# A change to a kernel

A Trainium2 kernel in Tile. Each change is traced through the code before it is run; then its result is given, and at the end why.

## The inputs

From the reference program:

~~~python
D_MODEL = 1024
BATCH = 1
SEQ = 512
DEPTH = 2
MIX_WIDTH = D_MODEL
ATTN_WIDTH = MIX_WIDTH // 2
SSM_WIDTH = MIX_WIDTH - ATTN_WIDTH
DIFF_HEAD_DIM = 64
DIFF_V_DIM = 2 * DIFF_HEAD_DIM
DIFF_N_HEADS = ATTN_WIDTH // DIFF_V_DIM
QK_WIDTH = DIFF_N_HEADS * 2 * DIFF_HEAD_DIM
V_WIDTH = DIFF_N_HEADS * DIFF_V_DIM
Q_BLOCK = 128
ROPE_THETA = 10000.0
SSM_GROUP = 16
SSM_N_GROUPS = SSM_WIDTH // SSM_GROUP
SSM_STATE = 64
DT_MIN = 0.001
DT_MAX = 0.1
IN_WIDTH = 2 * QK_WIDTH + V_WIDTH + SSM_WIDTH
D_FF = 4 * D_MODEL
ALPHA = (2.0 * DEPTH) ** 0.25
BETA = (8.0 * DEPTH) ** -0.25
LN_EPS = 1e-5
RMS_EPS = 1e-5
kernel_name = "hybrid_diffattn_s5_deepnorm"
_drawn_inputs = setup_inputs
def setup_inputs(seed: int = 0) -> dict:
    key = jax.random.key(seed)
    ks = jax.random.split(key, 24)
    f32 = jnp.float32
    nrm = lambda k, shape, s: jax.random.normal(k, shape, f32) * s
    G, P, C = SSM_N_GROUPS, SSM_STATE, SSM_GROUP
    n_idx = jnp.arange(P, dtype=f32)
    return {
        "x": nrm(ks[0], (BATCH, SEQ, D_MODEL), 1.0),
        "w_in": nrm(ks[1], (DEPTH, D_MODEL, IN_WIDTH), D_MODEL ** -0.5),
        "w_out": nrm(ks[2], (DEPTH, MIX_WIDTH, D_MODEL), BETA * MIX_WIDTH ** -0.5),
        "lam_qk": nrm(ks[3], (DEPTH, 4, DIFF_HEAD_DIM), 0.1),
        "subln_g": 1.0 + nrm(ks[4], (DEPTH, DIFF_V_DIM), 0.02),
        "ssm_lam_re": -0.5 + nrm(ks[5], (DEPTH, G, P), 0.01),
        "ssm_lam_im": jnp.pi * n_idx + nrm(ks[6], (DEPTH, G, P), 0.01),
        "ssm_log_dt": jax.random.uniform(ks[7], (DEPTH, G), f32, math.log(DT_MIN), math.log(DT_MAX)),
        "ssm_b_re": nrm(ks[8], (DEPTH, G, P, C), (2.0 * C) ** -0.5),
        "ssm_b_im": nrm(ks[9], (DEPTH, G, P, C), (2.0 * C) ** -0.5),
        "ssm_c_re": nrm(ks[10], (DEPTH, G, C, P), 2.0 ** -0.5),
        "ssm_c_im": nrm(ks[11], (DEPTH, G, C, P), 2.0 ** -0.5),
        "ssm_d": nrm(ks[12], (DEPTH, G, C), 1.0),
        "glu_w": nrm(ks[13], (DEPTH, SSM_WIDTH, SSM_WIDTH), SSM_WIDTH ** -0.5),
        "glu_b": nrm(ks[14], (DEPTH, SSM_WIDTH), 0.01),
        "ln1_g": 1.0 + nrm(ks[15], (DEPTH, D_MODEL), 0.02),
        "ln1_b": nrm(ks[16], (DEPTH, D_MODEL), 0.02),
        "w_ff1": nrm(ks[17], (DEPTH, D_MODEL, D_FF), D_MODEL ** -0.5),
        "w_ff2": nrm(ks[18], (DEPTH, D_FF, D_MODEL), BETA * D_FF ** -0.5),
        "ln2_g": 1.0 + nrm(ks[19], (DEPTH, D_MODEL), 0.02),
        "ln2_b": nrm(ks[20], (DEPTH, D_MODEL), 0.02),
    }
def setup_inputs(seed=0):
    import zlib
    import numpy as np
    out = dict(_drawn_inputs(seed))
    spreads = {}
    factors = {'lam_qk': 5.349,
     'subln_g': 8.0,
     'ssm_lam_re': 200.0,
     'glu_b': 200.0,
     'ssm_lam_im': 37.08,
     'ssm_log_dt': 41.936,
     'ssm_b_re': 49.84,
     'ssm_b_im': 49.368,
     'ssm_c_re': 50.584,
     'ssm_c_im': 50.048,
     'glu_w': 2.767}
    for name, (base, spread) in spreads.items():
        noise = np.random.default_rng([zlib.crc32(name.encode()), seed]).standard_normal(out[name].shape)
        drawn = base * np.exp(spread * noise) if base else spread * noise
        out[name] = __import__('jax').numpy.asarray(drawn.astype(out[name].dtype))
    for name, factor in factors.items():
        out[name] = (out[name] * factor).astype(out[name].dtype)
    return out
~~~

## The kernel

This version passes the check below. Parts that the changes do not touch are left out, as marked.

~~~python
import math
from contextlib import ExitStack, nullcontext
import numpy as np
import concourse.bass as bass
import concourse.tile as tile
from concourse import mybir
from concourse._compat import with_exitstack
F32 = mybir.dt.float32
F32R = mybir.dt.float32r
BF16 = mybir.dt.bfloat16
AF = mybir.ActivationFunctionType
ALU = mybir.AluOpType
AX = mybir.AxisListType
P = 128
D = 1024
SEQ = 512
L = 2
NH = 4
NB = SEQ // P
KD = D // P
T = 4
NP_ = 16
SC = 16
EPS = 1e-5
ALPHA = (2.0 * L) ** 0.25
MAGIC = 12582912.0
INV2PI = 0.15915494309189535
C1 = 6.28125
C2 = 0.0019340515136718750
C3 = 2 * math.pi - C1 - C2
SQ2PI = math.sqrt(2.0 / math.pi)
@with_exitstack
def trunk(ctx, tc, x, xt, w_qkv, w_u, w_glu, w_out, w_ff1, w_ff2, lam_qk, subln, lam_s, bc_s, d_s, glu_b,
          ln, cst, out, dbg=None):
    nc = tc.nc
    PE, V, A, G = nc.tensor, nc.vector, nc.scalar, nc.gpsimd
    PS = bass.MemoryType.PSUM
    const = ctx.enter_context(tc.tile_pool(name="const", bufs=1))
# ... lines 39 to 78 stand in the diff
    V.tensor_copy(maskb, cs[:, 128:256])
    mhalf = const.tile([P, NB], F32, name="mhalf")
    V.memset(mhalf, -0.5)
    xTh = big.tile([P, KD, SEQ], F32R, name="xTh")
    xTl = big.tile([P, KD, SEQ], F32R, name="xTl")
    mix = {}
    for c in range(4):
        raw = wp.tile([P, D], F32, tag="raw", name="raw", bufs=3)
        nc.sync.dma_start(out=raw, in_=xt[:, c * D:(c + 1) * D])
        r = raw.rearrange("p (k s) -> p k s", k=2)
        A.copy(xTh[:, 2 * c:2 * c + 2, :], r)
        V.tensor_tensor(xTl[:, 2 * c:2 * c + 2, :], r, xTh[:, 2 * c:2 * c + 2, :].bitcast(F32), op=ALU.subtract)
    def xblk(b):
        s = slice(b * P, (b + 1) * P)
        return [(xTh[:, k, s], xTl[:, k, s]) for k in range(KD)]
    NL = L * NP_
    sctx = ExitStack()
    st0 = sctx.enter_context(tc.tile_pool(name="st0", bufs=1))
    lqt = st0.tile([P, L, 2, 2, 64], F32, name="lqt")
    nc.sync.dma_start(out=lqt.rearrange("p a b c d -> p (a b c d)"), in_=lam_qk.partition_broadcast(P))
    lqp = st0.tile([P, L, 2, 64], F32, tag="lqp", name="lqp", bufs=1)
    V.tensor_tensor(lqp, lqt[:, :, :, 0, :], lqt[:, :, :, 1, :], op=ALU.mult)
    lqs = const.tile([P, L, 2], F32, name="lqs")
    V.tensor_reduce(out=lqs, in_=lqp, axis=AX.X, op=ALU.add)
    lqe = const.tile([P, L, 2], F32, name="lqe")
    A.activation(lqe, lqs, AF.Exp)
    nlam = const.tile([P, L], F32, name="nlam")
    V.tensor_tensor(nlam, lqe[:, :, 1], lqe[:, :, 0], op=ALU.subtract)
    gsub = const.tile([P, L], F32, name="gsub")
    nc.sync.dma_start(out=gsub, in_=subln)
    for l in range(L):
        li = 0.8 - 0.6 * math.exp(-0.3 * l)
        V.tensor_scalar(nlam[:, l:l + 1], nlam[:, l:l + 1], -li, None, op0=ALU.add)
        V.tensor_scalar(gsub[:, l:l + 1], gsub[:, l:l + 1], 1.0 - li, None, op0=ALU.mult)
    hb = const.tile([P, L, NB], F32, name="hb")
    nc.sync.dma_start(out=hb.rearrange("p a b -> p (a b)"), in_=glu_b)
    V.tensor_scalar(hb, hb, 0.5, None, op0=ALU.mult)
    dsk = const.tile([P, NL], F32, name="dsk")
    nc.sync.dma_start(out=dsk, in_=d_s)
    sm = const.tile([P, 3, NL], F32, name="sm")
    nc.sync.dma_start(out=sm.rearrange("p a b -> p (a b)"), in_=lam_s)
    cnt = [0]
    def t32():
        cnt[0] += 1
        return st0.tile([P, NL], F32, tag=f"sp{cnt[0]}", name=f"sp{cnt[0]}", bufs=1)
    def tt(a, b, op, o=None):
        if o is None:
            o = t32()
        V.tensor_tensor(o, a, b, op=op)
        return o
    def stt(a, s, b, op0, op1, o=None):
        if o is None:
            o = t32()
        V.scalar_tensor_tensor(out=o, in0=a, scalar=s, in1=b, op0=op0, op1=op1)
        return o
    def ts(a, s1, op0, s2=None, op1=None, o=None):
        if o is None:
            o = t32()
        if s2 is None:
            V.tensor_scalar(o, a, s1, None, op0=op0)
        else:
            V.tensor_scalar(o, a, s1, s2, op0=op0, op1=op1)
        return o
    def act(a, f, scale=1.0, o=None):
        if o is None:
            o = t32()
        A.activation(o, a, f, scale=scale)
        return o
    lre, lim = sm[:, 0, :], sm[:, 1, :]
    MU, AD, SU = ALU.mult, ALU.add, ALU.subtract
    dt = act(sm[:, 2, :], AF.Exp)
    xx = tt(lre, dt, MU)
    yy = tt(lim, dt, MU)
    ex = act(xx, AF.Exp)
    r4 = const.tile([P, NL], F32, name="r4")
    act(xx, AF.Exp, scale=4.0, o=r4)
    th = act(xx, AF.Tanh, scale=0.5)
    em1 = stt(ex, 1.0, th, AD, MU)
    kk = ts(yy, INV2PI, MU)
    kk = ts(kk, MAGIC, AD)
    kk = ts(kk, -MAGIC, AD)
    rr = stt(kk, -C1, yy, MU, AD)
    rr = stt(kk, -C2, rr, MU, AD)
    rr = stt(kk, -C3, rr, MU, AD)
    sh = act(rr, AF.Sin, scale=0.5)
    sq = act(rr, AF.Sin, scale=0.25)
    cm1 = stt(sh, -2.0, sh, MU, MU)
    cr = ts(cm1, 1.0, AD)
    chh = stt(sq, -2.0, sq, MU, MU)
    chh = ts(chh, 1.0, AD)
    sr = stt(sh, 2.0, chh, MU, MU)
    apr = const.tile([P, NL, T + 1], F32, name="apr")
    api = const.tile([P, NL, T + 1], F32, name="api")
    agr = const.tile([P, NL, T], F32, name="agr")
    agi = const.tile([P, NL, T], F32, name="agi")
# ... lines 174 to 177 left out
    for j in range(2, T + 1):
        p1 = tt(apr[:, :, j - 1], apr[:, :, 1], MU)
        p2 = tt(api[:, :, j - 1], api[:, :, 1], MU)
        tt(p1, p2, SU, apr[:, :, j])
        p1 = tt(apr[:, :, j - 1], api[:, :, 1], MU)
        p2 = tt(api[:, :, j - 1], apr[:, :, 1], MU)
        tt(p1, p2, AD, api[:, :, j])
    for j in range(T):
        V.tensor_copy(agr[:, :, j], apr[:, :, T - 1 - j])
        V.tensor_copy(agi[:, :, j], api[:, :, T - 1 - j])
    mre = tt(em1, cr, MU)
    mre = tt(mre, cm1, AD)
# ... lines 190 to 192 left out
    den = tt(d1, d2, AD)
    inv = t32()
    V.reciprocal(inv, den)
    n1 = tt(mre, lre, MU)
    n2 = tt(mim, lim, MU)
    n1 = tt(n1, n2, AD)
    cfr = const.tile([P, NL], F32, name="cfr")
    cfi = const.tile([P, NL], F32, name="cfi")
# ... lines 201 to 203 left out
    n1 = tt(n1, n2, SU)
    tt(n1, inv, MU, cfi)
    NBS, NST = 8, 16
    bsc = const.tile([P, NL, NBS], F32, name="bsc")
    bss = const.tile([P, NL, NBS], F32, name="bss")
    stc = const.tile([P, NL, NST], F32, name="stc")
    sts = const.tile([P, NL, NST], F32, name="sts")
    def dbl(c, s):
        c2 = stt(s, -2.0, s, MU, MU)
        c2 = ts(c2, 1.0, AD)
        s2 = stt(s, 2.0, c, MU, MU)
        return c2, s2
    ec, es = dbl(cr, sr)
    ec, es = dbl(ec, es)
    for (tc_, ts_, n) in ((bsc, bss, NBS), (stc, sts, NST)):
        V.memset(tc_[:, :, 0:1], 1.0)
        V.memset(ts_[:, :, 0:1], 0.0)
        m = 1
        while m < n:
            w = [P, NL, m]
            ecb = ec.unsqueeze(2).to_broadcast(w)
            esb = es.unsqueeze(2).to_broadcast(w)
            q = [st0.tile([P, NL, NBS], F32, tag=f"q{i}", name=f"q{i}", bufs=1)[:, :, :m] for i in range(4)]
            tt(tc_[:, :, :m], ecb, MU, q[0])
            tt(ts_[:, :, :m], esb, MU, q[1])
            tt(tc_[:, :, :m], esb, MU, q[2])
            tt(ts_[:, :, :m], ecb, MU, q[3])
            tt(q[0], q[1], SU, tc_[:, :, m:2 * m])
            tt(q[2], q[3], AD, ts_[:, :, m:2 * m])
            ec, es = dbl(ec, es)
            m *= 2
    sctx.close()
    sb = ctx.enter_context(tc.tile_pool(name="sb", bufs=2))
    sets = []
    gx = big.tile([P, 2, 4, P], F32, name="gx")
    G.memset(gx, 0.0)
    for i in range(2):
        hx = big.tile([P, 2, 4, P], F32, name=f"hx{i}")
        mx = big.tile([P, 4, P], F32, name=f"mx{i}")
        for t_ in (hx, mx):
            G.memset(t_, 0.0)
        sets.append((hx, mx))
    bb = {}
    def ssm_layer_params(l):
        w = [P, NP_, SC]
        bt = slot().rearrange("p (r a c) -> p r a c", r=2, a=NP_)
        nc.sync.dma_start(out=bt.rearrange("p r a c -> p (r a c)"), in_=bc_s[l, :, 0:512])
        ct = const.tile([P, 2, NP_, SC], F32, tag="ct", name="ct", bufs=1)
        nc.sync.dma_start(out=ct.rearrange("p r a c -> p (r a c)"), in_=bc_s[l, :, 512:1024])
        bbt = const.tile([P, 2, NP_, SC], F32, tag="bbt", name="bbt", bufs=1)
        ls = slice(l * NP_, (l + 1) * NP_)
        cr_ = cfr[:, ls].unsqueeze(2).to_broadcast(w)
        ci_ = cfi[:, ls].unsqueeze(2).to_broadcast(w)
        q = slot().rearrange("p (r a c) -> p r a c", r=2, a=NP_)
        tt(bt[:, 0], cr_, MU, q[:, 0])
        tt(bt[:, 1], ci_, MU, q[:, 1])
        tt(q[:, 0], q[:, 1], SU, bbt[:, 0])
        tt(bt[:, 0], ci_, MU, q[:, 0])
        tt(bt[:, 1], cr_, MU, q[:, 1])
        tt(q[:, 0], q[:, 1], AD, bbt[:, 1])
        ts(ct[:, 1], -1.0, MU, o=ct[:, 1])
        bb[l] = (bbt[:, 0], bbt[:, 1], ct[:, 0], ct[:, 1])
    pars = {}
    def ssm_pars(l, qd):
        br, bi, c_re, c_in = bb[l]
        hx, mx = sets[qd % 2]
        psl = slice(qd * 4, qd * 4 + 4)
        al = slice(l * NP_ + qd * 4, l * NP_ + qd * 4 + 4)
        w = [P, 4, T, SC]
        def cmul(vr, vi, pr, pi, dst, opr, opi):
            vr = vr[:, psl].unsqueeze(2).to_broadcast(w)
            vi = vi[:, psl].unsqueeze(2).to_broadcast(w)
            pr = pr.unsqueeze(3).to_broadcast(w)
            pi = pi.unsqueeze(3).to_broadcast(w)
            q = []
            for i in range(2):
                q_ = slot().rearrange("p (r a t c) -> p r a t c", r=2, a=4, t=T)
                q += [q_[:, 0], q_[:, 1]]
            tt(vr, pr, MU, q[0])
            tt(vi, pi, MU, q[1])
            tt(vr, pi, MU, q[2])
# ... lines 285 to 317 stand in the diff
        b_s = bss[:, al].unsqueeze(2).to_broadcast(w2)
        s_c = stc[:, al].unsqueeze(3).to_broadcast(w2)
        s_s = sts[:, al].unsqueeze(3).to_broadcast(w2)
        q = slot().rearrange("p (a s b) -> p a s b", a=4, s=NST)
        tv = [t_.rearrange("p a (s b) -> p a s b", s=NST) for t_ in tab]
        tt(b_c, s_c, MU, tv[0])
        tt(b_s, s_s, MU, q)
        tt(tv[0], q, SU, tv[0])
        tt(b_c, s_s, MU, tv[1])
        tt(b_s, s_c, MU, q)
# ... lines 328 to 428 stand in the diff
        tpf = tp.rearrange("p a b -> p (a b)")
        mh, ml = slot(F32R), slot(F32R)
# ... lines 431 to 452 stand in the diff
            for j in range(4):
# ... lines 454 to 460 stand in the diff
        a1, a2 = sw(), sw()
        tt(c_, zr, MU, a1)
        tt(s_, zi, MU, a2)
        tt(a1[:, :, 0:P - 1], a2[:, :, 0:P - 1], SU, xr[:, :, 1:P])
        a3, a4 = sw(), sw()
# ... lines 466 to 517 stand in the diff
        V.bn_aggr(mv, st)
        ve = sb.tile([P, 1], F32, tag="ve", name="ve", bufs=2)
        ts(mv[:, 1:2], EPS, AD, o=ve)
        rt = sb.tile([P, 1], F32, tag="rt", name="rt", bufs=2)
        G.tensor_tensor(rt, ve, mhalf[:, 0:1], op=ALU.pow)
        for i in range(2):
            xh_ = xb[i]
            V.scalar_tensor_tensor(out=xh_, in0=xh_, scalar=mv[:, 0:1], in1=gb[i], op0=SU, op1=MU)
            V.scalar_tensor_tensor(out=xh_, in0=xh_, scalar=rt, in1=gb[2 + i], op0=MU, op1=AD)
            if which == 1:
                dst = out if last else xs[l + 1]
                nc.sync.dma_start(out=dst[b * P:(b + 1) * P, i * 512:(i + 1) * 512], in_=xh_)
        if last:
            return
        for i in range(2):
            tp = ps.tile([P, 4, P], F32, tag="t", name="tp", bufs=2)
            for j in range(4):
                k = 4 * i + j
                PE.transpose(tp[:, j, :], xb[i][:, j * P:(j + 1) * P], ident)
            hs = xTh[:, 4 * i:4 * i + 4, b * P:(b + 1) * P]
            ls_ = xTl[:, 4 * i:4 * i + 4, b * P:(b + 1) * P]
            A.copy(hs, tp)
            V.tensor_tensor(ls_, tp, hs.bitcast(F32), op=SU)
# ... lines 541 to 556 stand in the diff
                evac(half, b, acc)
                if half == 1 and fin is not None:
# ... lines 559 to 581 stand in the diff
        gb1 = ln_gb(l, 0)
        def evac1(half, b, acc):
            xh_ = xbs[b][half]
            stt(xh_, ALPHA, acc, MU, AD, xh_)
            V.bn_stats(sts_[b][:, half, :], xh_)
        nat(mix, lambda half, c: w_out[l, half, c], KORD, evac1, lambda b: lnorm(l, 0, b, xbs[b], sts_[b], gb1))
        gb2 = None
# ... lines 589 to 601 stand in the diff
                A.copy(hT[tI][0], r_)
# ... lines 603 to 608 stand in the diff
                    stt(xh_, ALPHA, acc, MU, AD, xh_)
                else:
                    tt(xh_, acc, AD, xh_)
                if q == 3:
                    V.bn_stats(sts_[b][:, half, :], xh_)
# ... lines 614 to 630 stand in the diff
    o = {}
    x = a["x"].reshape(512, 1024)
    o["x"] = x
    o["xt"] = x.T.reshape(8, 128, 512).transpose(1, 0, 2).reshape(128, 4096)
    w = a["w_in"].reshape(L, 4, 2, 128, 2048)
    q, k, v, u = (w[..., j * 512:(j + 1) * 512].reshape(L, 4, 2, 128, 4, 128) for j in range(4))
    qkv = np.stack([q, k, v], axis=5)
    o["w_qkv"] = qkv.transpose(0, 4, 1, 3, 2, 5, 6).reshape(L, 4, 4, 128, 768)
    o["w_u"] = a["w_in"][:, :, 1536:].reshape(L, 8, 128, 4, 128).transpose(0, 3, 2, 1, 4).reshape(L, 4, 128, 1024)
    g = a["glu_w"].reshape(L, 4, 128, 2, 2, 128)
    o["w_glu"] = g.transpose(0, 3, 2, 4, 1, 5).reshape(L, 2, 128, 1024)
    o["w_out"] = a["w_out"].reshape(L, 4, 2, 128, 2, 512).transpose(0, 4, 1, 3, 2, 5).reshape(L, 2, 4, 128, 1024)
    o["w_ff1"] = a["w_ff1"].reshape(L, 8, 128, 32, 128).transpose(0, 3, 2, 1, 4).reshape(L, 32, 128, 1024)
    o["w_ff2"] = (a["w_ff2"].reshape(L, 4, 4, 2, 128, 2, 512).transpose(0, 1, 5, 2, 4, 3, 6)
                  .reshape(L, 4, 2, 4, 128, 1024))
    o["lam_qk"] = a["lam_qk"].reshape(L * 4 * 64)
    o["subln"] = a["subln_g"].T
    def gp(z):
        return z.reshape(L, 16, 2, 64).transpose(2, 3, 0, 1).reshape(128, L * 16)
    ld = np.broadcast_to(a["ssm_log_dt"][:, :, None], (L, 32, 64))
    o["lam_s"] = np.concatenate([gp(a["ssm_lam_re"]), gp(a["ssm_lam_im"]), gp(ld)], axis=1)
    def bl(z):
        return z.reshape(L, 16, 2, 64, 16).transpose(0, 2, 3, 1, 4).reshape(L, 128, 256)
# ... lines 654 to 660 stand in the diff
                        np.concatenate([a["ln2_g"], a["ln2_b"]], axis=1)], axis=1)
    o["cst"] = _consts()
    return {k: np.ascontiguousarray(v) for k, v in o.items()}
_ORDER = ["x", "xt", "w_qkv", "w_u", "w_glu", "w_out", "w_ff1", "w_ff2", "lam_qk", "subln", "lam_s", "bc_s", "d_s",
          "glu_b", "ln", "cst"]
def kernel(**inputs):
    import concourse.bacc as bacc
    from concourse.bass_utils import run_bass_kernel_spmd
    nc = bacc.Bacc("TRN2", target_bir_lowering=False, num_devices=1)
    lay = _layout(inputs)
    arrays, args = {}, []
    for n in _ORDER:
        a = lay[n]
        arrays[f"in_{n}_dram"] = a
        args.append(nc.dram_tensor(f"in_{n}_dram", a.shape, mybir.dt.from_np(a.dtype), kind="ExternalInput").ap())
    o = nc.dram_tensor("out_0_dram", (512, 1024), F32, kind="ExternalOutput").ap()
    with tile.TileContext(nc) as tc:
        trunk(tc, *args, o)
    r = run_bass_kernel_spmd(nc, [arrays], core_ids=[0])
    return r.results[0]["out_0_dram"].reshape(1, 512, 1024)
~~~

## The check

Each version is built for the chip and then run in the instruction-level simulator with its race detector on. The run must end, and the outputs must be finite and agree with the reference within bounds. A version can fail by a data race, a semaphore race, a deadlock, NaN or inf, wrong values, a read of memory that it has not written, or a refusal by the build. The simulator fills memory that was never written with NaN and refuses most reads of bytes that still belong to an earlier tile. Tile gives a tile its slot at its first write; tiles of one tag take their slots in the order in which the code first writes them, while other ready work may be reordered; a deadlock over slots is found when the kernel is built.

## Change 1, to the kernel above

~~~diff
--- before.py
+++ after.py
@@ -39,40 +39,36 @@
     big = ctx.enter_context(tc.tile_pool(name="big", bufs=1))
     wp = ctx.enter_context(tc.tile_pool(name="wp", bufs=1))
     ps = ctx.enter_context(tc.tile_pool(name="ps", bufs=1, space=PS))
-    WB = 10
-    SLOTS = 44
-    def slot(dt=F32):
-        return sb.tile([P, 512], dt, tag="slot", name="slot", bufs=SLOTS)
+    WB = 5
+    BUFS = {"slot": 25, "xq": 8, "at": 5, "rt": 2, "u": 4}
+    def slot(dt=F32, tag="slot"):
+        return sb.tile([P, 512], dt, tag=tag, name=tag, bufs=BUFS[tag])
     def v4(t_):
         return t_.rearrange("p (a b) -> p a b", a=4)
     def early(n):
         return tc.high_priority(offset=n)
-    def wsplit(src, n, width, k):
+    def wsplit(src, width, k):
         with early(1200):
             raw = wp.tile([P, D], F32, tag="raw", name="raw", bufs=3)
-            nc.sync.dma_start(out=raw[:, :n * width], in_=src)
-        res = []
-        for i in range(n):
-            with early(500):
-                hi = wp.tile([P, 512], F32R, tag="whi", name="whi", bufs=WB)
-                lo = wp.tile([P, 512], F32R, tag="wlo", name="wlo", bufs=WB)
-                r = raw[:, i * width:(i + 1) * width]
-                A.copy(hi[:, :width], r)
-                V.tensor_tensor(lo[:, :width], r, hi[:, :width].bitcast(F32), op=ALU.subtract)
-            for j in range(k):
-                s = slice(j * (width // k), (j + 1) * (width // k))
-                res.append((hi[:, s], lo[:, s]))
-        return res
+            nc.sync.dma_start(out=raw[:, :width], in_=src)
+        with early(500):
+            hi = wp.tile([P, D], F32R, tag="whi", name="whi", bufs=WB)
+            lo = wp.tile([P, D], F32R, tag="wlo", name="wlo", bufs=WB)
+            A.copy(hi[:, :width], raw[:, :width])
+            V.tensor_tensor(lo[:, :width], raw[:, :width], hi[:, :width].bitcast(F32), op=ALU.subtract)
+        n = width // k
+        return [(hi[:, j * n:(j + 1) * n], lo[:, j * n:(j + 1) * n]) for j in range(k)]
     def mm3(o, a, b, first, last):
         PE.matmul(o, a[0], b[0], start=first, stop=False)
         PE.matmul(o, a[0], b[1], start=False, stop=False)
         PE.matmul(o, a[1], b[0], start=False, stop=last)
-    cs = const.tile([P, 528], F32, name="cs")
+    cs = const.tile([P, 720], F32, name="cs")
     nc.sync.dma_start(out=cs, in_=cst)
     ident = cs[:, 0:128]
-    mask16 = cs[:, 256:272]
+    mask32 = cs[:, 656:688]
+    gmask = cs[:, 688:720]
     rc = cs[:, 272:400].rearrange("p (b d) -> p b d", b=NB)
-    rs = cs[:, 400:528].rearrange("p (b d) -> p b d", b=NB)
+    rs = cs[:, 400:656].rearrange("p (b h d) -> p b h d", b=NB, h=2)
     identb = const.tile([P, P], BF16, name="identb")
     maskb = const.tile([P, P], BF16, name="maskb")
     V.tensor_copy(identb, ident)
@@ -285,33 +281,35 @@
             tt(vi, pr, MU, q[3])
             for g2 in range(2):
                 s = slice(g2 * 64, g2 * 64 + 64)
-                o = dst[s, :, :, s].rearrange("p r a (t c) -> p r a t c", t=T)
-                V.tensor_tensor(o[:, 0], q[0][s], q[1][s], op=opr)
-                V.tensor_tensor(o[:, 1], q[3][s], q[2][s], op=opi)
+                o = dst[s].rearrange("p r a (t g c) -> p r a t g c", t=T, g=2)
+                V.tensor_tensor(o[:, 0, :, :, g2, :], q[0][s], q[1][s], op=opr)
+                V.tensor_tensor(o[:, 1, :, :, g2, :], q[3][s], q[2][s], op=opi)
         cmul(br, bi, agr[:, al], agi[:, al], gx, SU, AD)
         cmul(c_re, c_in, apr[:, al, 1:], api[:, al, 1:], hx, AD, SU)
         gt = []
         for r in range(2):
-            tp = ps.tile([P, 4, P], F32, tag="t", name="tp", bufs=2)
+            tp = s5ps()
             for j in range(4):
                 PE.transpose(tp[:, j, :], gx[:, r, j, :], ident)
             gt.append(v4(slot()))
             A.copy(gt[r], tp)
-        kp = ps.tile([P, 4, P], F32, tag="t", name="kp", bufs=2)
+        kp = s5ps()
         for j in range(4):
             o = kp[:, 0, j * SC:(j + 1) * SC]
             PE.matmul(o, gx[:, 0, j, :], c_re[:, qd * 4 + j, :], start=True, stop=False)
             PE.matmul(o, gx[:, 1, j, :], c_in[:, qd * 4 + j, :], start=False, stop=True)
-        dm = sb.tile([P, 4, SC], F32, tag="dm", name="dm", bufs=1)
-        wd = [P, 4, SC]
-        tt(dsk[:, al].unsqueeze(2).to_broadcast(wd), mask16.unsqueeze(1).to_broadcast(wd), MU, dm)
-        ks = sb.tile([P, 4, SC], F32, tag="ks", name="ks", bufs=2)
-        tt(kp[:, 0, 0:64].rearrange("p (a c) -> p a c", a=4), dm, AD, ks)
-        for g2 in range(2):
-            for t in range(T):
-                n = (t + 1) * SC
-                nc.sync.dma_start(out=mx[g2 * 64:g2 * 64 + n, :, g2 * 64 + t * SC:g2 * 64 + (t + 1) * SC],
-                                  in_=ks[g2 * 64 + (T - 1 - t) * SC:g2 * 64 + 64])
+        wd = [P, 4, 2, SC]
+        dm = sb.tile([P, 4, 2 * SC], F32, tag="dm", name="dm", bufs=1)
+        tt(dsk[:, al].unsqueeze(2).to_broadcast([P, 4, 2 * SC]), mask32.unsqueeze(1).to_broadcast([P, 4, 2 * SC]), MU, dm)
+        m3 = mx[:, :, 96:128]
+        V.tensor_tensor(m3.rearrange("p a (g c) -> p a g c", g=2),
+                        kp[:, 0, 0:64].rearrange("p (a c) -> p a c", a=4).unsqueeze(2).to_broadcast(wd),
+                        gmask.rearrange("p (g c) -> p g c", g=2).unsqueeze(1).to_broadcast(wd), op=MU)
+        tt(m3, dm, AD, m3)
+        for t in range(T - 1):
+            for r in range(t + 1):
+                A.copy(mx[r * 32:(r + 1) * 32, :, t * 32:(t + 1) * 32],
+                       mx[(r + 3 - t) * 32:(r + 4 - t) * 32, :, 96:128])
         tab = [v4(slot()) for r in range(2)]
         w2 = [P, 4, NST, NBS]
         b_c = bsc[:, al].unsqueeze(2).to_broadcast(w2)
@@ -328,101 +326,103 @@
         tt(tv[1], q, AD, tv[1])
         pars[l, qd] = (gt, hx, mx, tab)
     qk_t, v_t = {}, {}
-    def qkv(l, h):
+    def qkv_w(l, h):
         w = []
         for c in range(4):
-            w += wsplit(w_qkv[l, h, c], 2, 384, 1)
-        v = v4(slot())
-        qT, kT = slot(), slot()
-        for b in range(NB):
-            acc = ps.tile([P, 512], F32, tag="acc", name="acc", bufs=3)
-            xb_ = xblk(b)
-            for k in range(KD):
-                mm3(acc[:, :384], xb_[k], w[k], k == 0, k == KD - 1)
-            A.copy(v[:, b, :], acc[:, 256:384])
-            wr = [P, 8, 32]
-            src = acc[:, 0:256].rearrange("p (g r) -> p g r", r=32)
-            srv = acc[:, 0:256].rearrange("p (g h r) -> p g h r", h=2, r=32)
-            rt_ = slot()
-            t1 = rt_[:, 0:256].rearrange("p (g r) -> p g r", r=32)
-            t2 = rt_[:, 256:512].rearrange("p (g h r) -> p g h r", h=2, r=32)
-            cb = rc[:, b, :].unsqueeze(1).to_broadcast(wr)
-            sbb = rs[:, b, :].unsqueeze(1).to_broadcast([P, 4, 32])
-            V.tensor_tensor(t1, src, cb, op=MU)
-            V.tensor_tensor(t2[:, :, 0, :], srv[:, :, 1, :], sbb, op=MU)
-            V.tensor_tensor(t2[:, :, 1, :], srv[:, :, 0, :], sbb, op=MU)
-            t1v = t1.rearrange("p (g h) r -> p g h r", h=2)
-            V.tensor_tensor(t1v[:, :, 0, :], t1v[:, :, 0, :], t2[:, :, 0, :], op=SU)
-            V.tensor_tensor(t1v[:, :, 1, :], t1v[:, :, 1, :], t2[:, :, 1, :], op=AD)
-            tp = ps.tile([P, 4, P], F32, tag="t", name="tp", bufs=2)
-            for i, o in ((0, qT), (1, kT)):
-                PE.transpose(tp[:, i, :], rt_[:, i * P:(i + 1) * P], ident)
-                A.copy(o[:, b * P:(b + 1) * P], tp[:, i, :])
-        qk_t[l, h] = (qT, kT)
-        v_t[l, h] = v
+            w += wsplit(w_qkv[l, h, c], 768, 2)
+        v = v4(slot(tag="xq"))
+        qT, kT = slot(tag="xq"), slot(tag="xq")
+        qk_t[l, h] = (qT, kT, v, w)
+    def qkv_b(l, h, b):
+        if b == 0:
+            qkv_w(l, h)
+        qT, kT, v, w = qk_t[l, h]
+        acc = ps.tile([P, 512], F32, tag="acc", name="acc", bufs=2)
+        xb_ = xblk(b)
+        for k in range(KD):
+            mm3(acc[:, :384], xb_[k], w[k], k == 0, k == KD - 1)
+        rt_ = slot(tag="rt")
+        A.copy(rt_[:, 0:256], acc[:, 0:256])
+        A.copy(v[:, b, :], acc[:, 256:384])
+        t1 = rt_[:, 0:256].rearrange("p (g r) -> p g r", r=32)
+        src = rt_[:, 0:256].rearrange("p (g h r) -> p g h r", h=2, r=32)
+        t2 = rt_[:, 256:512].rearrange("p (g h r) -> p g h r", h=2, r=32)
+        cb = rc[:, b, :].unsqueeze(1).to_broadcast([P, 8, 32])
+        for i in range(2):
+            V.tensor_tensor(t2[:, :, i, :], src[:, :, 1 - i, :], rs[:, b, i, :].unsqueeze(1).to_broadcast([P, 4, 32]),
+                            op=MU)
+        V.tensor_tensor(t1, t1, cb, op=MU)
+        V.tensor_tensor(rt_[:, 0:256], rt_[:, 0:256], rt_[:, 256:512], op=AD)
+        tp = ps.tile([P, 4, P], F32, tag="t", name="tp", bufs=2)
+        for i in range(2):
+            PE.transpose(tp[:, i, :], rt_[:, i * P:(i + 1) * P], ident)
+        A.activation(qT[:, b * P:(b + 1) * P], tp[:, 0, :], AF.Copy, scale=0.125)
+        A.copy(kT[:, b * P:(b + 1) * P], tp[:, 1, :])
     u_t = {}
-    def uproj(l, cts):
-        for ct in cts:
-            w = wsplit(w_u[l, ct], 2, 512, 4)
-            acc = ps.tile([P, 512], F32, tag="acc", name="acc", bufs=3)
-            for k in range(KD):
-                mm3(acc, w[k], (xTh[:, k, :], xTl[:, k, :]), k == 0, k == KD - 1)
-            ut = v4(slot())
-            A.copy(ut, acc.rearrange("p (n t) -> p t n", t=T))
-            u = v4(slot())
-            for j in range(4):
-                for g2 in range(2):
-                    s0 = (2 * j + g2) * SC
-                    for t in range(T):
-                        nc.sync.dma_start(out=u[g2 * 64 + t * SC:g2 * 64 + (t + 1) * SC, j, :],
-                                          in_=ut[s0:s0 + SC, t, :])
-            u_t[l, ct] = u
-    def attn(l, h):
-        qT, kT = qk_t.pop((l, h))
-        v = v_t.pop((l, h))
-        o = ps.tile([P, NB, P], F32, tag="o", name="o", bufs=1)
-        r1 = sb.tile([P, NB], F32, tag="r1s", name="r1s", bufs=2)
-        ss = sb.tile([P, NB], F32, tag="ss", name="ss", bufs=2)
-        for b in range(NB):
-            n = (b + 1) * P
-            sc = ps.tile([P, 2, 512], F32, tag="sc", name="sc", bufs=1)
-            for m in range(2):
-                r = slice(64 * m, 64 * m + 64)
-                PE.matmul(sc[:, m, :n], qT[r, b * P:n], kT[r, :n], start=True, stop=False)
-                PE.matmul(sc[:, m, b * P:n], identb, maskb, start=False, stop=True)
-            mxx = sb.tile([P, 2], F32, tag="mxx", name="mxx", bufs=2)
-            V.tensor_reduce(out=mxx, in_=sc[:, :, :n], axis=AX.X, op=ALU.max)
-            nm = sb.tile([P, 2], F32, tag="nm", name="nm", bufs=2)
-            V.tensor_scalar(nm, mxx, -0.125, None, op0=MU)
-            pr = [slot(), slot()]
-            sm_ = sb.tile([P, 2], F32, tag="smx", name="smx", bufs=2)
-            for m in range(2):
-                A.activation(pr[m][:, :n], sc[:, m, :n], AF.Exp, bias=nm[:, m:m + 1], scale=0.125,
-                             accum_out=sm_[:, m:m + 1])
-            ri = sb.tile([P, 2], F32, tag="ri", name="ri", bufs=2)
-            V.reciprocal(ri, sm_)
-            kap = sb.tile([P, 1], F32, tag="kap", name="kap", bufs=2)
-            stt(sm_[:, 0:1], nlam[:, l:l + 1], ri[:, 1:2], MU, MU, kap)
-            V.tensor_copy(r1[:, b:b + 1], ri[:, 0:1])
-            a = pr[0]
-            stt(pr[1][:, :n], kap, pr[0][:, :n], MU, AD, a[:, :n])
-            at = ps.tile([P, 4, P], F32, tag="t", name="at", bufs=2)
-            for j in range(b + 1):
-                PE.transpose(at[:, j, :], a[:, j * P:(j + 1) * P], ident)
-            ats = v4(slot())
-            A.copy(ats[:, :b + 1, :], at[:, :b + 1, :])
-            for j in range(b + 1):
-                PE.matmul(o[:, b, :], ats[:, j, :], v[:, j, :], start=(j == 0), stop=(j == b))
-            jk = sb.tile([P, P], F32, tag="jk", name="jk", bufs=1)
-            A.activation(jk, o[:, b, :], AF.Square, accum_out=ss[:, b:b + 1])
+    def uproj(l, ct):
+        w = wsplit(w_u[l, ct], 1024, 8)
+        acc = ps.tile([P, 512], F32, tag="acc", name="acc", bufs=2)
+        for k in range(KD):
+            mm3(acc, w[k], (xTh[:, k, :], xTl[:, k, :]), k == 0, k == KD - 1)
+        u = v4(slot(tag="u"))
+        av = acc.rearrange("p (n t) -> p t n", t=T)
+        for j in range(4):
+            for t in range(T):
+                A.copy(u[t * 32:(t + 1) * 32, j, :], av[j * 32:(j + 1) * 32, t, :])
+        u_t[l, ct] = u
+    at_t = {}
+    def attn_u(l, h, b):
+        qT, kT, v, _ = qk_t[l, h]
+        if b == 0:
+            at_t[l, h] = (v4(slot(tag="at")), sb.tile([P, NB, 2], F32, tag="ri", name="ri", bufs=2),
+                          sb.tile([P, NB], F32, tag="ss", name="ss", bufs=2))
+        on, ri, ss = at_t[l, h]
+        n = (b + 1) * P
+        if b < 2:
+            sc = ps.tile([P, 2, 256], F32, tag="sc", name="sc", bufs=2)
+            scm = [sc[:, 0, :], sc[:, 1, :]]
+        else:
+            scm = [ps.tile([P, 512], F32, tag="sc", name="sc", bufs=2) for m in range(2)]
+        nm = sb.tile([P, 2], F32, tag="nm", name="nm", bufs=2)
+        for m in range(2):
+            r = slice(64 * m, 64 * m + 64)
+            PE.matmul(scm[m][:, :n], qT[r, b * P:n], kT[r, :n], start=True, stop=False)
+            PE.matmul(scm[m][:, b * P:n], identb, maskb, start=False, stop=True)
+            if b >= 2:
+                V.tensor_reduce(out=nm[:, m:m + 1], in_=scm[m][:, :n], axis=AX.X, op=ALU.max, negate=True)
+        if b < 2:
+            V.tensor_reduce(out=nm, in_=sc[:, :, :n], axis=AX.X, op=ALU.max, negate=True)
+        pr = [slot(tag="at"), slot(tag="at")]
+        sm_ = sb.tile([P, 2], F32, tag="smx", name="smx", bufs=2)
+        for m in range(2):
+            A.activation(pr[m][:, :n], scm[m][:, :n], AF.Exp, bias=nm[:, m:m + 1], accum_out=sm_[:, m:m + 1])
+        V.reciprocal(ri[:, b, :], sm_)
+        kap = sb.tile([P, 1], F32, tag="kap", name="kap", bufs=2)
+        stt(sm_[:, 0:1], nlam[:, l:l + 1], ri[:, b, 1:2], MU, MU, kap)
+        a = pr[0]
+        stt(pr[1][:, :n], kap, pr[0][:, :n], MU, AD, a[:, :n])
+        at = ps.tile([P, 4, P], F32, tag="t", name="at", bufs=2)
+        for j in range(b + 1):
+            PE.transpose(at[:, j, :], a[:, j * P:(j + 1) * P], ident)
+        ats = v4(slot(tag="at"))
+        A.copy(ats[:, :b + 1, :], at[:, :b + 1, :])
+        o = ps.tile([P, 512], F32, tag="t", name="o", bufs=2)
+        for j in range(b + 1):
+            PE.matmul(o[:, 0:P], ats[:, j, :], v[:, j, :], start=(j == 0), stop=(j == b))
+        A.copy(on[:, b, :], o[:, 0:P])
+        jk = sb.tile([P, P], F32, tag="jk", name="jk", bufs=1)
+        A.activation(jk, o[:, 0:P], AF.Square, accum_out=ss[:, b:b + 1])
+    def attn_fin(l, h):
+        on, ri, ss = at_t.pop((l, h))
         f = [sb.tile([P, NB], F32, tag=f"f{i}", name=f"f{i}", bufs=1) for i in range(5)]
+        r1 = ri[:, :, 0]
         tt(r1, r1, MU, f[0])
         stt(ss, 1.0 / P, f[0], MU, MU, f[1])
         ts(f[1], EPS, AD, o=f[2])
         G.tensor_tensor(f[3], f[2], mhalf, op=ALU.pow)
         tt(f[3], r1, MU, f[4])
-        on = v4(slot())
-        tt(o, f[4].unsqueeze(2).to_broadcast([P, NB, P]), MU, on)
+        for b in range(NB):
+            A.activation(on[:, b, :], on[:, b, :], AF.Copy, scale=f[4][:, b:b + 1])
         tp = ps.tile([P, 4, P], F32, tag="t", name="tp", bufs=2)
         for b in range(NB):
             PE.transpose(tp[:, b, :], on[:, b, :], ident)
@@ -431,22 +431,24 @@
         A.activation(mh, tpf, AF.Copy, scale=gsub[:, l:l + 1])
         stt(tpf, gsub[:, l:l + 1], mh.bitcast(F32), MU, SU, ml)
         mix[h] = (mh, ml)
-    def ssm(l, qd):
+    ssm_s = {}
+    def sw():
+        return v4(slot())
+    def s5ps():
+        return ps.tile([P, 4, P], F32, tag="s5", name="s5", bufs=2)
+    def ssm_a(l, qd):
         gt, hx, mx, tab = pars.pop((l, qd))
         u = u_t.pop((l, qd))
-        sp = ps.tile([P, 2, 512], F32, tag="sc", name="sp", bufs=1)
-        spv = sp.rearrange("p r (a n) -> p r a n", a=4)
+        spv = [s5ps(), s5ps()]
         for j in range(4):
             for r in range(2):
-                PE.matmul(spv[:, r, j, :], gt[r][:, j, :], u[:, j, :], start=True, stop=True)
-        def sw():
-            return v4(slot())
+                PE.matmul(spv[r][:, j, :], gt[r][:, j, :], u[:, j, :], start=True, stop=True)
         c_, s_ = tab
         t1, t2, t3, t4 = sw(), sw(), sw(), sw()
-        tt(c_, spv[:, 0], MU, t1)
-        tt(s_, spv[:, 1], MU, t2)
-        tt(c_, spv[:, 1], MU, t3)
-        tt(s_, spv[:, 0], MU, t4)
+        tt(c_, spv[0], MU, t1)
+        tt(s_, spv[1], MU, t2)
+        tt(c_, spv[1], MU, t3)
+        tt(s_, spv[0], MU, t4)
         tt(t1, t2, AD, t1)
         tt(t3, t4, SU, t3)
         for (src, dst) in ((t1, t2), (t3, t4)):
@@ -454,7 +456,9 @@
                 i = l * NP_ + qd * 4 + j
                 V.tensor_tensor_scan(out=dst[:, j, :], data0=r4[:, i:i + 1].to_broadcast([P, P]),
                                      data1=src[:, j, :], initial=0.0, op0=MU, op1=AD)
-        zr, zi = t2, t4
+        ssm_s[l, qd] = (t2, t4, u, hx, mx, tab)
+    def ssm_b(l, qd):
+        zr, zi, u, hx, mx, (c_, s_) = ssm_s.pop((l, qd))
         xr, xi = sw(), sw()
         V.memset(xr[:, :, 0:1], 0.0)
         V.memset(xi[:, :, 0:1], 0.0)
@@ -466,52 +470,53 @@
         tt(s_, zr, MU, a3)
         tt(c_, zi, MU, a4)
         tt(a3[:, :, 0:P - 1], a4[:, :, 0:P - 1], AD, xi[:, :, 1:P])
-        yp = ps.tile([P, 4, P], F32, tag="t", name="yp", bufs=2)
-        ypv = yp.rearrange("p t (a g c) -> p a g t c", a=4, g=2)
+        ssm_s[l, qd] = (xr, xi, u, hx, mx)
+    def ssm_c(l, qd):
+        xr, xi, u, hx, mx = ssm_s.pop((l, qd))
+        yp = s5ps()
+        ypv = yp.rearrange("p t (a g) -> p a t g", a=4)
         def gtc(t_):
-            return t_.rearrange("p (g t c) -> p g t c", g=2, t=T)
+            return t_.rearrange("p (t g) -> p t g", t=T)
         for j in range(4):
             PE.matmul(ypv[:, j], u[:, j, :], gtc(mx[:, j, :]), start=True, stop=False)
             PE.matmul(ypv[:, j], xr[:, j, :], gtc(hx[:, 0, j, :]), start=False, stop=False)
             PE.matmul(ypv[:, j], xi[:, j, :], gtc(hx[:, 1, j, :]), start=False, stop=True)
         g1, g2 = sw(), sw()
         A.activation(g1, yp, AF.Square)
-        ts(g1, 0.044715, MU, 1.0, AD, o=g1)
-        tt(g1, yp, MU, g2)
-        A.activation(g1, g2, AF.Tanh, scale=SQ2PI)
+        V.scalar_tensor_tensor(out=g2.rearrange("p a b -> p (a b)"), in0=g1.rearrange("p a b -> p (a b)"),
+                               scalar=1.0 / 0.044715, in1=yp.rearrange("p a b -> p (a b)"), op0=AD, op1=MU)
+        A.activation(g1, g2, AF.Tanh, scale=SQ2PI * 0.044715)
         yn = sw()
         V.scalar_tensor_tensor(out=yn.rearrange("p a b -> p (a b)"), in0=g1.rearrange("p a b -> p (a b)"), scalar=1.0,
                                in1=yp.rearrange("p a b -> p (a b)"), op0=AD, op1=MU)
-        tp = ps.tile([P, 4, P], F32, tag="t", name="tp", bufs=2)
+        tp = s5ps()
         for t in range(T):
             PE.transpose(tp[:, t, :], yn[:, t, :], ident)
         tpf = tp.rearrange("p a b -> p (a b)")
         mh, ml = slot(F32R), slot(F32R)
         A.activation(mh, tpf, AF.Copy, scale=0.5)
         stt(tpf, 0.5, mh.bitcast(F32), MU, SU, ml)
-        mix["y", qd] = (mh, ml)
-    def glu(l):
-        s2s = []
-        for c in range(2):
-            w = wsplit(w_glu[l, c], 2, 512, 4)
-            for i in range(2):
-                ct = 2 * c + i
-                acc = ps.tile([P, 512], F32, tag="acc", name="acc", bufs=3)
-                for k in range(4):
-                    mm3(acc, w[4 * i + k], mix["y", k], k == 0, k == 3)
-                t_ = slot()
-                A.activation(t_, acc, AF.Tanh, scale=0.5, bias=hb[:, l, ct:ct + 1])
-                yh, yl = mix["y", ct]
-                y_ = slot()
-                tt(yh.bitcast(F32), yl.bitcast(F32), AD, y_)
-                V.scalar_tensor_tensor(out=y_, in0=t_, scalar=1.0, in1=y_, op0=AD, op1=MU)
-                sv = y_.rearrange("p (t n) -> p t n", t=T)
-                mh, ml = slot(F32R), slot(F32R)
-                hv = mh.rearrange("p (n t) -> p t n", t=T)
-                lv = ml.rearrange("p (n t) -> p t n", t=T)
-                A.activation(hv, sv, AF.Copy, scale=0.5)
-                V.scalar_tensor_tensor(out=lv, in0=sv, scalar=0.5, in1=hv.bitcast(F32), op0=MU, op1=SU)
-                mix[4 + ct] = (mh, ml)
+        y32 = slot(tag="u")
+        A.activation(y32, tpf, AF.Copy, scale=0.5)
+        mix["y", qd] = (mh, ml, y32)
+    glu_wt = {}
+    def glu(l, ct):
+        if ct % 2 == 0:
+            glu_wt[l] = wsplit(w_glu[l, ct // 2], 1024, 8)
+        w = glu_wt[l]
+        acc = ps.tile([P, 512], F32, tag="acc", name="acc", bufs=2)
+        for k in range(4):
+            mm3(acc, w[4 * (ct % 2) + k], mix["y", k], k == 0, k == 3)
+        y_ = slot()
+        A.activation(y_, acc, AF.Tanh, scale=0.5, bias=hb[:, l, ct:ct + 1])
+        V.scalar_tensor_tensor(out=y_, in0=y_, scalar=1.0, in1=mix["y", ct][2], op0=AD, op1=MU)
+        sv = y_.rearrange("p (t n) -> p t n", t=T)
+        mh, ml = slot(F32R), slot(F32R)
+        hv = mh.rearrange("p (n t) -> p t n", t=T)
+        lv = ml.rearrange("p (n t) -> p t n", t=T)
+        A.activation(hv, sv, AF.Copy, scale=0.5)
+        V.scalar_tensor_tensor(out=lv, in0=sv, scalar=0.5, in1=hv.bitcast(F32), op0=MU, op1=SU)
+        mix[4 + ct] = (mh, ml)
     def lnorm(l, which, b, xb, st, gb):
         last = l == L - 1 and which == 1
         mv = sb.tile([P, 2], F32, tag="mv", name="mv", bufs=2)
@@ -541,16 +546,16 @@
     def ln_gb(l, which):
         g = []
         for i in range(4):
-            g.append(slot())
+            g.append(slot(tag="at"))
             nc.sync.dma_start(out=g[i], in_=ln[l, which, i * 512:(i + 1) * 512].partition_broadcast(P))
         return g
     def nat(act_, wfun, korder, evac, fin):
         for half in range(2):
             w = []
             for c in range(4):
-                w += wsplit(wfun(half, c), 2, 512, 1)
+                w += wsplit(wfun(half, c), 1024, 2)
             for b in range(NB):
-                acc = ps.tile([P, 512], F32, tag="acc", name="acc", bufs=3)
+                acc = ps.tile([P, 512], F32, tag="acc", name="acc", bufs=2)
                 for i, k in enumerate(korder):
                     s = slice(b * P, (b + 1) * P)
                     mm3(acc, (act_[k][0][:, s], act_[k][1][:, s]), w[k], i == 0, i == len(korder) - 1)
@@ -559,23 +564,54 @@
                     fin(b)
     dram = ctx.enter_context(tc.tile_pool(name="dram", bufs=1, space=bass.MemoryType.DRAM))
     xs = [x] + [dram.tile([SEQ, D], F32, name=f"xs{l}") for l in range(1, L)]
-    KORD = [0, 1, 2, 3, 4, 5, 6, 7]
+    KORD = [4, 5, 6, 7, 0, 1, 2, 3]
+    NPRE = 1
     for l in range(L):
-        ssm_layer_params(l)
-        qkv(l, 0)
+        def Q(h, b):
+            return lambda: qkv_b(l, h, b)
+        def U(c):
+            return lambda: uproj(l, c)
+        qs = [[Q(h, b) for b in range(NB)] for h in range(NH)]
+        us = [U(c) for c in range(NB)]
+        gs = [(lambda c=c: glu(l, c)) for c in range(4)]
+        back = (us + qs[0] if l == 0 else qs[0] + us) + qs[1] + qs[2] + qs[3] + gs
+        att = [[], [], [], []]
         for h in range(NH):
-            uproj(l, [h])
-            ssm_pars(l, h)
-            attn(l, h)
-            ssm(l, h)
-            if h + 1 < NH:
-                qkv(l, h + 1)
-        glu(l)
+            att[h] = [(lambda h=h, b=b: attn_u(l, h, b)) for b in range(NB)]
+        side = {i: [] for i in range(len(back) + 1)}
+        for h in range(NH):
+            t0 = 8 + 4 * h if (h or l == 0) else 4
+            for b in range(NB):
+                side[min(t0 + b, len(back))].append(att[h][b])
+            side[min(t0 + NB, len(back))].append(lambda h=h: attn_fin(l, h))
+        s5 = []
+        npre = 0 if l == 0 else NPRE
+        for qd in range(4):
+            if qd >= npre:
+                s5.append(lambda qd=qd: ssm_pars(l, qd))
+            s5.append(lambda qd=qd: ssm_a(l, qd))
+            s5.append(lambda qd=qd: ssm_b(l, qd))
+            s5.append(lambda qd=qd: ssm_c(l, qd))
+        first, lastt = (1, 19) if l == 0 else (5, 19)
+        for i, f in enumerate(s5):
+            side[first + (i * (lastt - first + 1)) // len(s5)].append(f)
+        if l == 0:
+            ssm_layer_params(l)
+        for i in range(len(back) + 1):
+            if i < len(back):
+                p0 = tc.cur_priority
+                back[i]()
+                d = tc.cur_priority - p0
+            else:
+                d = 0
+            with early(d):
+                for f in side[i]:
+                    f()
         xbs, sts_ = {}, {}
         for b in range(NB):
             xb = []
             for i in range(2):
-                xb.append(slot())
+                xb.append(slot(tag="xq"))
                 nc.sync.dma_start(out=xb[i], in_=xs[l][b * P:(b + 1) * P, i * 512:(i + 1) * 512])
             xbs[b] = xb
             sts_[b] = sb.tile([P, 2, 6], F32, tag="st", name="st", bufs=8)
@@ -589,13 +625,13 @@
         for q in range(4):
             hT = {}
             for tI in range(8):
-                w = wsplit(w_ff1[l, 8 * q + tI], 2, 512, 4)
-                acc = ps.tile([P, 512], F32, tag="acc", name="acc", bufs=3)
+                w = wsplit(w_ff1[l, 8 * q + tI], 1024, 8)
+                acc = ps.tile([P, 512], F32, tag="acc", name="acc", bufs=2)
                 parts = [slice(0, 256), slice(256, 512)] if (q == 0 and tI < 3) else [slice(0, 512)]
                 for s in parts:
                     for k in range(KD):
                         mm3(acc[:, s], w[k], (xTh[:, k, s], xTl[:, k, s]), k == 0, k == KD - 1)
-                r_ = slot()
+                r_ = slot(tag="rt")
                 hT[tI] = (slot(F32R), slot(F32R))
                 A.activation(r_, acc, AF.Relu)
                 tt(r_, r_, MU, r_)
@@ -603,6 +639,10 @@
                 tt(r_, hT[tI][0].bitcast(F32), SU, hT[tI][1])
             if q == 0:
                 gb2 = ln_gb(l, 1)
+            if q == 1 and l + 1 < L:
+                ssm_layer_params(l + 1)
+                for qd in range(NPRE):
+                    ssm_pars(l + 1, qd)
             def evac2(half, b, acc, q=q):
                 xh_ = xbs[b][half]
                 if q == 0:
@@ -614,17 +654,19 @@
             nat(hT, lambda half, c: w_ff2[l, q, half, c], KORD, evac2,
                 (lambda b: lnorm(l, 1, b, xbs[b], sts_[b], gb2)) if q == 3 else None)
 def _consts():
-    c = np.zeros((128, 528), np.float32)
+    c = np.zeros((128, 720), np.float32)
     c[:, 0:128] = np.eye(128, dtype=np.float32)
     i = np.arange(128)
     c[:, 128:256] = np.where(i[None, :] <= i[:, None], 0.0, -3e38)
-    tt = (i // 16) % 4
-    c[:, 256:272] = ((tt == 3)[:, None] & ((i % 16)[:, None] == np.arange(16)[None, :])).astype(np.float32)
+    j = np.arange(32)
+    c[:, 656:688] = ((i // 32 == 3)[:, None] & ((i % 32)[:, None] == j[None, :])).astype(np.float32)
+    c[:, 688:720] = ((i // 16 % 2)[:, None] == (j // 16)[None, :]).astype(np.float32)
     pos = np.arange(512, dtype=np.float32)
     inv = (np.float32(10000.0) ** (-np.arange(0, 64, 2, dtype=np.float32) / np.float32(64))).astype(np.float32)
     ang = pos[:, None] * inv[None, :]
     c[:, 272:400] = np.cos(ang).reshape(4, 128, 32).transpose(1, 0, 2).reshape(128, 128)
-    c[:, 400:528] = np.sin(ang).reshape(4, 128, 32).transpose(1, 0, 2).reshape(128, 128)
+    sn = np.sin(ang).reshape(4, 128, 32).transpose(1, 0, 2)
+    c[:, 400:656] = np.stack([-sn, sn], axis=2).reshape(128, 256)
     return c
 def _layout(i):
     a = {k: np.asarray(v) for k, v in i.items()}
@@ -654,7 +696,7 @@
     def cl(z):
         return z.reshape(L, 16, 2, 16, 64).transpose(0, 2, 4, 1, 3).reshape(L, 128, 256)
     o["bc_s"] = np.concatenate([bl(a["ssm_b_re"]), bl(a["ssm_b_im"]), cl(a["ssm_c_re"]), cl(a["ssm_c_im"])], axis=2)
-    d = np.broadcast_to(a["ssm_d"].reshape(L, 16, 2, 1, 16), (L, 16, 2, 4, 16))
+    d = np.broadcast_to(a["ssm_d"].reshape(L, 16, 1, 2, 16), (L, 16, 4, 2, 16))
     o["d_s"] = d.transpose(2, 3, 4, 0, 1).reshape(128, L * 16)
     o["glu_b"] = a["glu_b"].reshape(L, 4, 128).transpose(2, 0, 1).reshape(128, L * 4)
     o["ln"] = np.stack([np.concatenate([a["ln1_g"], a["ln1_b"]], axis=1),
~~~

### Trace

1. The hunks, in order.
- Pools: `whi`/`wlo` become [P,1024] x 5; `slot` splits into tags slot 25, xq 8, at 5, rt 2, u 4; `cs` widens to 720 columns.
- `ssm_pars`: columns (t g c); PSUM tag `s5`; `mx` built by VectorE and ScalarE copies between partition ranges instead of DMAs.
- `qkv_w`/`qkv_b`: tags xq, rt; rope from SBUF with signed `rs`; 0.125 folded into `qT`; `acc` bufs 2.
- `uproj`: `u` filled by ScalarE copies from `acc`; tag u.
- `attn_u`/`attn_fin`: `sc` one bank x 2; `negate=True`; tag at; `o` in tag t.
- `ssm_a/b/c`: tag s5; GELU refactored; new `y32` in tag u.
- `glu` per column tile; `mix["y", k]` has three members.
- `ln_gb` to tag at; `nat` with 1024-wide weights.
- Driver: `back`/`side` interleave, `KORD` reordered, `xbs` in xq, layer 1 parameters moved into the FFN.
- `_consts`, `d_s` layout.

2. PSUM. acc 2 + t 2 + sc 2 + s5 2 = 8 banks of 2 KiB. `sc` as [P,2,256] fp32 is 2048 bytes, so it fits one bank.

3. SBUF. Slots 25+8+5+2+4 = 44, as before; whi/wlo 5 x 4 KiB equals 10 x 2 KiB. Growth: `cs` +768 bytes, `dm` +256, `ks` -512. The growth is small.

4. Order for l=0. `back` = U0..U3 (0-3), Q0 (4-7), Q1 (8-11), Q2 (12-15), Q3 (16-19), glu (20-23). Heads start at t0 = 8, 12, 16, 20; `attn_fin` sits at 12, 16, 20, 24. `s5` has 16 items at 1 + (19i)//16: 1,2,3,4 | 5,6,8,9 | 10,11,12,14 | 15,16,17,18. `ssm_a(qd)` at 2, 6, 11, 16 follows U(qd), and `ssm_c(3)` at 18 precedes glu at 20. All dictionary lookups are met.

5. Tag xq, 8 slots. Each head takes v, qT and kT. Does the ninth tile find a slot? Head 2 is first written at back[12]: v2 is seventh, qT2 eighth, kT2 ninth. Head 0 was last read by `attn_u(0,3)` at side[11], which needs nothing from head 2, so three slots come free. Head 3 at back[16] follows side[15] likewise. The eight `xbs` need all heads released, and `attn_u(3,3)` does not read `xbs`. No cycle here.

6. Tag at, 5 slots. Per unit: pr0, pr1, ats, with `on` first written after ats. At side[12], `attn_u(1,0)` precedes `attn_fin(0)`: on(0) is live, then pr0, pr1, ats, on(1): five tiles, an exact fit. `ri` and `ss` hold heads 0 and 1 in two slots. `ln_gb(l,0)` takes four, beside `on`, once `attn_u(3,3)` has released pr0, pr1 and ats. `gb2` waits for `gb1`, whose last readers are the `lnorm` calls of the first `nat`, written earlier.

7. Tag u, 4 slots: `u` in `uproj` and `y32` in `ssm_c`. Write order for l=0: u0 (back 0), u1 (1), u2 (2), u3 (3), then y32_0 (side 4), y32_1 (9), y32_2 (14), y32_3 (18). y32_q needs u_q released. The last reader of u_q is `PE.matmul(ypv[:, j], u[:, j, :], gtc(mx[:, j, :]), ...)` in the same `ssm_c`, and `y32` is written from `tpf`, downstream of those matmuls. So y32_0 takes u0's slot, and at side 18 the four slots hold y32_0..3, read by `glu` at 20-23. For l=1, U0..U3 sit at back 4-7, after layer 0's glu. The count closes exactly.

8. Tag slot, 25. Long-lived tiles at glu(3): mix["y"] mh/ml 8 (each glu reads all four k), mix[0..2] 6 (fin at 12, 16, 20), mix[4..6] 6, total 20, plus y_, mh, ml = 23. `attn_fin(3)` at 24 adds 2 after the y tiles are released. At `ssm_a(3)`, side 16: y0..2 give 6, mix[0], mix[1] give 4, gt 2, tab 2, t1..t4 4: 18. `ssm_b(3)`: 10 + tab 2 + z 2 + xr, xi, a1..a4 6 = 20. In the FFN, hT holds 16, released by `nat` of that q; gt and tab of layer 1 add 4 from q=1, cmul adds 2 transient tiles. hT of the next q begins with 5 free slots and continues as the previous `nat` finishes. It stays within 25.

9. Weights, 5 slots. `qkv_w` and each half of `nat` hold four at once; the fifth prefetches and further ones wait on matmuls written earlier. In l=1, Q0 holds four through back 3 before U0. `raw` waits only on its own split.

10. Tag s5, 2 slots. `ssm_pars`: tp, tp, kp; each tp is freed by `A.copy(gt[r], tp)`. `ssm_a` holds both until t1..t4. `ssm_c`: yp then tp; two at most. Tag t: `at` is freed by the copy to `ats`, then `o`.

11. Row tiles in one bank. For b<2, `scm = [sc[:, 0, :], sc[:, 1, :]]` share a bank; m=0 uses rows 0-63, m=1 rows 64-127. The Trainium skill, "PSUM — Partial Sum Buffer", says different row tiles must not write one bank at once and that matmuls start and complete in program order. The sequence is row tile 0, full-array mask matmul, row tile 64 with `start=True`, mask. The two row tiles are not adjacent, but the K=128 mask matmul is directly followed by a K=64 matmul on rows 64-127 into the same bank, with only queue order between them. The rows overlap, which speaks for serial execution; a detector that treats any differing tile in one bank as a conflict would flag it. Before the change the two m sat in separate banks. This stays a possible fault. On values, m=1's start clears bits after m=0's group has ended, so data survives.

12. Operands. The cross-partition `A.copy` calls use 32 partitions starting at 0/32/64/96. The cmul output `o[:, 0, :, :, g2, :]` has three free dims, a, t, c. `m3` reads one PSUM input. All 128 columns of `u` are written; the `mx` blocks (r,t) with r > t keep their memset zeros. `negate=True`: the Trainium skill does not say whether the builder accepts it.

13. Values. `mx` block (r,t) copies block r+3-t, lag t-r, as before. `gmask` keeps matching g; `mask32` puts D on lag 0; `d_s` is now (t g c). Rope: t2[0] = x2·(-sin), t2[1] = x1·sin, written before `t1` is overwritten. GELU: (y²+1/k)·y·k = y+ky³. `mm3` indexes only [0] and [1]. `glu` keeps both 0.5 factors. `ssm_pars(1,0)` overwrites `sets[0]` after layer 0's readers.

14. Weighing. No certain fault appears; slot counts for u, at and xq close tightly but exactly. The riskiest new access is the shared `sc` bank for b<2, closed, if at all, by `PE.matmul(scm[m][:, b * P:n], identb, maskb, start=False, stop=True)` standing between the two row tiles. A bank conflict there ranks first among possible faults, a slot deadlock second, a refusal of `negate` third. The forecast is a pass, with moderate confidence.

Verdict before the run: it passes the check (chance of passing: 57 in 100).

### Result

The version failed with a data race.

~~~text
PsumBankConflict: PSUM bank conflict (core 0): PE WRITE(sc_1054) and the earlier PE WRITE(sc_1054) both use PSUM bank 6, partitions 0-31, and nothing orders them: the earlier instruction is PE instruction #262 and engine PE is only synchronized with PE instructions through #233. PSUM collision: two Tensor Engine matmuls from different row tiles (stationary operands at SBUF partitions 0 and 64, tiling mode 64x128) write the same PSUM bank quadrant (partitions 0-127 and 0-127) without ordering. The PE array runs different row tiles of one tiling mode concurrently; on trn2 this is NRT error 1004 (PSUM_COLLISION) at 4 or more fp32 columns per matmul and silently wrong sums at 1-2 columns.
Prior Instruction I-1056 :  PE Matmult out=[dt.float32@sc_1054_set:[[512, 128], [1, 128]]] in=[dt.float32@xq_717_set:[[512, 64], [1, 128]], dt.float32@xq_716_set:[[512, 64], [1, 128]]] start_tensor_calc=True stop_tensor_calc=False tile_size=(64, 128) tile_position=(0, 0) 
Current Instruction I-1058 :  PE Matmult out=[dt.float32@sc_1054_set+256:[[512, 128], [1, 128]]] in=[dt.float32@xq_717_set+32768:[[512, 64], [1, 128]], dt.float32@xq_716_set+32768:[[512, 64], [1, 128]]] start_tensor_calc=True stop_tensor_calc=False tile_size=(64, 128) tile_position=(64, 0) 
~~~

## Trying a fix

Step 11 found this fault: in `attn_u` with `b < 2`, I-1056 at tile position (0, 0) and I-1058 at (64, 0) both write `sc_1054` in bank 6. The mask matmul between them does not order them. Each row tile needs its own PSUM tile.

~~~diff
--- before.py
+++ after.py
@@ -379,9 +379,5 @@
         on, ri, ss = at_t[l, h]
         n = (b + 1) * P
-        if b < 2:
-            sc = ps.tile([P, 2, 256], F32, tag="sc", name="sc", bufs=2)
-            scm = [sc[:, 0, :], sc[:, 1, :]]
-        else:
-            scm = [ps.tile([P, 512], F32, tag="sc", name="sc", bufs=2) for m in range(2)]
+        scm = [ps.tile([P, 512], F32, tag="sc", name="sc", bufs=2) for m in range(2)]
         nm = sb.tile([P, 2], F32, tag="nm", name="nm", bufs=2)
         for m in range(2):
@@ -389,8 +385,5 @@
             PE.matmul(scm[m][:, :n], qT[r, b * P:n], kT[r, :n], start=True, stop=False)
             PE.matmul(scm[m][:, b * P:n], identb, maskb, start=False, stop=True)
-            if b >= 2:
-                V.tensor_reduce(out=nm[:, m:m + 1], in_=scm[m][:, :n], axis=AX.X, op=ALU.max, negate=True)
-        if b < 2:
-            V.tensor_reduce(out=nm, in_=sc[:, :, :n], axis=AX.X, op=ALU.max, negate=True)
+            V.tensor_reduce(out=nm[:, m:m + 1], in_=scm[m][:, :n], axis=AX.X, op=ALU.max, negate=True)
         pr = [slot(tag="at"), slot(tag="at")]
         sm_ = sb.tile([P, 2], F32, tag="smx", name="smx", bufs=2)
~~~

Both score tiles are live until their `Exp` reads, so the two row tiles land in different banks, and a reused bank is written only after its readers. The two `sc` slots already serve the units with `b >= 2` this way, so PSUM stays at eight banks. No other printed matmul contracts over 64 partitions. The remaining risk is a later fault that the early stop hid, in values or in another ordering; a pass is likely. Chance of passing: 82 in 100.

The patched version passed the check.

The pass confirms that the two row tiles in separate banks clear the race, and the patched version was not run on a chip. The patch cures the fault. It gives up the packing for `b < 2`: such a unit now takes both `sc` slots, so two units' scores cannot be held at once, and one `tensor_reduce` becomes two. No other printed place shows the slip, and no hunk was tested alone.

## Why change 1 failed

The rule comes from the Trainium skill, "PSUM — Partial Sum Buffer": different row tiles may not write one bank at once, and software must synchronise them. The original `sc` of [P, 2, 512] fp32 gave each m its own bank. That page reports error 1004 at 4 or more fp32 columns; whether the mask matmul keeps the pair apart on silicon was not run.

The trace in hindsight. Step 11 found the pair and left it open: "The rows overlap, which speaks for serial execution". Step 14 then took the access as "closed, if at all, by" the mask matmul and forecast a pass. The assumption was that an intervening full-array matmul orders two row tiles, though step 11 noted "only queue order between them" and the page it cited requires software synchronisation. One 2048-byte tile, operands at partitions 0 and 64, and no reader between the two matmuls should have ranked as a fault in the first attention unit.

Step 11 also weighed the mask matmul against the m=1 matmul; the reported pair is the two K=64 matmuls. The bank count of step 2 and the stage indices of step 4 hold on recount. Step 6 is false on one point: the loop over `h` appends `attn_fin(0)` to `side[12]` before `attn_u(1,0)`, so head 0's `on` has its last reader written before head 1's tiles, and the count there is four tiles in five slots, not an exact fit. The lesser suspicions, a slot deadlock and a refusal of `negate=True`, did not come true: the patched version keeps both the slot counts and the argument, and passes.

To carry over. When a change packs two PSUM outputs into one 2 KiB bank, check the start partitions of the operands of the matmuls that write them. If they are different row tiles of one tiling mode and write one bank quadrant, queue order or a matmul placed between them is not the synchronisation the rule asks for; separate banks, a wait or an explicit drain is.
